# A change to a kernel

A Trainium2 kernel in raw Bass. Each change is traced through the code before it is run; then its result is given, and at the end why.

## The inputs

From the reference program:

~~~python
D_MODEL = 2048
BATCH = 1
SEQ = 256
DEPTH = 1
DEC_BATCH = 8
DEC_SEQ = 4
PAST_LEN = 1024
PAGE_SIZE = 128
HEAD_DIM = 128
N_MIX_HEADS = D_MODEL // HEAD_DIM
MEM_HEADS = 4
FOX_HEADS = (N_MIX_HEADS - MEM_HEADS) // 2
HGRN_HEADS = N_MIX_HEADS - MEM_HEADS - FOX_HEADS
FOX_W = FOX_HEADS * HEAD_DIM
HGRN_W = HGRN_HEADS * HEAD_DIM
MEM_W = MEM_HEADS * HEAD_DIM
MIX_W = FOX_W + HGRN_W + MEM_W
IN_W = 3 * FOX_W + FOX_HEADS + 4 * HGRN_W + MEM_W
MEM_TOKENS = 256
Q_BLOCK = 128
HGRN_CHUNK = 64
N_GROUPS = 4
EXPERTS_PER_GROUP = 8
N_EXPERTS = N_GROUPS * EXPERTS_PER_GROUP
EXPERT_FF = D_MODEL // 4
TOP_K = 2
MOE_BLOCK = 128
EPS = 1e-6
FOX_FORGET_BIAS = 2.0
kernel_name = 'hymba_fox_hgrn2_hier_moe_step'
~~~

The reference program's inputs, by name, type and shape:

~~~text
x_prompt: float32 [1, 256, 2048]
x_sample: float32 [8, 4, 2048]
cache_fox_k: float32 [1, 80, 128, 6, 128]
cache_fox_v: float32 [1, 80, 128, 6, 128]
cache_fox_logf: float32 [1, 80, 128, 6]
cache_mem_k: float32 [1, 8, 256, 4, 128]
cache_mem_v: float32 [1, 8, 256, 4, 128]
state_hgrn: float32 [1, 8, 6, 128, 128]
page_table: int32 [8, 8]
mem_prompt: float32 [1, 256, 2048]
g_attn_norm: float32 [1, 2048]
w_in: float32 [1, 2048, 5894]
b_fox_f: float32 [1, 6]
g_fox_q: float32 [1, 128]
g_fox_k: float32 [1, 128]
lb_logits: float32 [2, 768]
g_hgrn_out: float32 [1, 128]
g_mem_norm: float32 [1, 2048]
w_mem_kv: float32 [1, 2048, 1024]
g_mem_q: float32 [1, 128]
g_mem_k: float32 [1, 128]
w_out: float32 [1, 2048, 2048]
g_ffn_norm: float32 [1, 2048]
w_router_group: float32 [1, 2048, 4]
b_router_group: float32 [1, 4]
w_router_expert: float32 [1, 2048, 32]
b_router_expert: float32 [1, 32]
w_gate_e: float32 [1, 32, 2048, 512]
w_up_e: float32 [1, 32, 2048, 512]
w_down_e: float32 [1, 32, 512, 2048]
~~~

## The kernel

This version passes the check below. Parts that the changes do not touch are left out, as marked.

~~~python
from contextlib import ExitStack
import concourse.bass as bass
from concourse import mybir
D = 2048
P = 128
KC = D // P
SEQ = 256
NB, NL = 8, 4
NS = NB * NL
T = SEQ + NS
TILES = [(0, P), (P, P), (SEQ, NS)]
MEM = 256
HF, HG, HM = 6, 6, 4
FW, MW = HF * P, HM * P
IN_W = 7 * FW + HF + MW
FF_COL = 3 * FW
NPG, PG = 8, 128
POOL = 80
# ... lines 19 to 22 left out
NE, NG, EPG = 32, 4, 8
# ... lines 24 to 28 left out
HQ, HFG, HI, HGT, FQ, FK, FV, MQ = 0, 6, 12, 18, 24, 30, 36, 42
NBLK = 46
NN = HF + HF + HM + HM + HG
SLOTS = 32
XQ = P // SLOTS
QUADS = NE // XQ
GROUPS = 6
FRONT = 4480
# ... lines 37 to 39 left out
def build(nc, x_prompt, x_sample, cache_fox_k, cache_fox_v, cache_fox_logf, cache_mem_k, cache_mem_v,
# ... lines 41 to 47 left out
    ds = bass.ds
# ... lines 49 to 52 left out
    w_out_d = w_out[0].rearrange("(k p) n -> p k n", p=P)
# ... lines 54 to 58 left out
    w_rg_d = w_router_group[0].rearrange("(k p) n -> p k n", p=P)
    w_re_d = w_router_expert[0].rearrange("(k p) n -> p k n", p=P)
# ... lines 61 to 63 left out
    v_pages = cache_fox_v[0].rearrange("g t h d -> g t (h d)")
    ctx = ExitStack()
    with ctx:
# ... lines 67 to 69 left out
        def sem(name):
            return ctx.enter_context(nc.semaphore(name))
        ident = sb("ident", [P, P])
        ones = sb("ones", [P, P])
# ... lines 74 to 85 left out
        one_t = sb("one_t", [P, 1])
        lbw = sb("lbw", [P, 6, HG])
        gq = sb("gq", [P, 5])
        ssq = sb("ssq", [P, 8])
        rstd = sb("rstd", [P, 8])
        b_f = sb("b_f", [HF, 1])
        G_ATT, G_MEM, G_FFN = cols[:, 0:KC], cols[:, KC:2 * KC], cols[:, 2 * KC:3 * KC]
# ... lines 93 to 95 left out
        arena = sb("arena", [P, 45888])
        def view(off, *dims):
            n = 1
            for d in dims:
                n *= d
            a = arena[:, off:off + n]
            if len(dims) == 2:
                return a.rearrange("p (a b) -> p a b", b=dims[1])
            if len(dims) == 3:
                return a.rearrange("p (a b c) -> p a b c", b=dims[1], c=dims[2])
            return a
        RAW = 0
        CAT = RAW + NBLK * T
        MRAW = CAT + KC * T
        MTOK = MRAW + 8 * MEM
        TOK = MTOK + 2 * 1024
        WORK = TOK + 9 * FW
        raw = view(RAW, NBLK, T)
# ... lines 114 to 117 left out
        cat = view(CAT, KC, T)
# ... lines 119 to 121 left out
        ktok, vtok = (view(TOK + n * 3 * FW, 3, FW) for n in range(2))
# ... lines 123 to 135 left out
        front = sb("front", [P, FRONT])
# ... lines 137 to 154 left out
        s_in = [view(MTOK + n * NB * P, NB, P) for n in range(2)]
        ktil = in_front(P, 3, P)
        parity = sb("parity", [P, 2])
# ... lines 158 to 166 stand in the diff
        mk_in = view(MRAW, 2, MW)
# ... lines 168 to 177 stand in the diff
        HSC = TOK + 3 * D
        UNIT5 = HSC + 3 * D
        YT = UNIT5 + UNIT
        FREE = YT + KC * T
# ... lines 182 to 196 left out
        hT = view(FREE, FB, P)
        hS = view(FREE + FB * P, FFW)
# ... lines 199 to 206 stand in the diff
            nonlocal LATE
            n = 1
            for d in dims:
                n *= d
            LATE += n
            assert LATE <= LATE_END
            return view(LATE - n, *dims)
        logits = late(3, NG + NE)
        b_rt = late(NG + NE)[0:1]
# ... lines 216 to 218 left out
        c1g = late(3, NE)
        slot_of = late(3, NE)
        iota1 = late(SLOTS)
# ... lines 222 to 230 stand in the diff
        g_hT = view(HSC, FB, T)
        gbc = view(HSC + FB * T, T)
        gcol = view(FREE, 3, P)
# ... lines 234 to 237 left out
        PARTS = [(t, c) for t in range(3) for c in range(4)]
        LAST_PARTS = [(t, c) for c in range(4) for t in range(3)]
# ... lines 240 to 245 stand in the diff
            t, c, m = HTF[f]
            return PS[:, 4 * (f % 2), :].rearrange("p (c t) -> p c t", c=m)[:, :, 0:TILES[t][1]]
        q_fox = sb("q_fox", [P, HF * 36])
        q_mem = sb("q_mem", [P, HM, 32])
# ... lines 250 to 255 left out
        ptab_row = sb("ptab_row", [1, NB * NPG], i32)
# ... lines 257 to 267 left out
        after_page = sb("after_page", [NB * HF, NPG])
        sq = in_front(P, 2, T)
        hn_r = in_front(P, T)
# ... lines 271 to 276 stand in the diff
        cols_set = sem("cols_set")
        gains_set = sem("gains_set")
# ... lines 279 to 290 left out
        hn_sum = sem("hn_sum")
# ... lines 292 to 311 left out
        out_done = sem("out_done")
# ... lines 313 to 320 stand in the diff
        h_rstd = sem("h_rstd")
        h_scl = sem("h_scl")
        ht_filled = sem("ht_filled")
# ... lines 324 to 330 stand in the diff
        unit_in = [sem(f"unit_in{n}") for n in range(6)]
        group_in = unit_in[0:3]
        moe_prep = sem("moe_prep")
# ... lines 334 to 336 left out
        overflow_set = sem("overflow_set")
# ... lines 338 to 344 stand in the diff
        xg_drained = sem("xg_drained")
# ... lines 346 to 384 left out
        gate_done = sem("gate_done")
# ... lines 386 to 395 left out
        pa_out = sem("pa_out")
# ... lines 397 to 400 left out
        kt_filled = sem("kt_filled")
        kt_act = sem("kt_act")
        kt_dve = sem("kt_dve")
        q_clear = sem("q_clear")
        q_set = sem("q_set")
        d_scored = sem("d_scored")
        v_in, V_IN0 = (v_loaded, s_loaded[0]), (0, 16 * HG // 2)
# ... lines 408 to 413 left out
        d_ot = sem("d_ot")
        d_t = sem("d_t")
        d_tc = sem("d_tc")
        d_pv = sem("d_pv")
        d_out = sem("d_out")
        dve_step = sem("dve_step")
        NORM = [(mem_tok_in[:, 0], P, 3), (mem_tok_in[:, 1], P, 4),
# ... lines 421 to 425 left out
        NORMS = [(raw[:, FQ + h, :], T, 0) for h in range(HF)] + [(raw[:, FK + h, :], T, 1) for h in range(2)] + \
                [(mraw[:, h, :], MEM, 3) for h in range(HM)] + [(raw[:, FK + h, :], T, 1) for h in range(2, HF)]
        NA = len(NORMS)
# ... lines 429 to 432 left out
        SUMS = [range(4 * q, 4 * q + 4) for q in range(4)] + [range(NA, NA + 4), range(NA + 4, NA + 6), range(NB0, NN)]
# ... lines 434 to 436 left out
        SPREAD = [range(4 * q, 4 * q + 4) for q in range(4)] + [range(n, n + 2) for n in (NB0, NB0 + 2, NA, NA + 2, NA + 4)]
# ... lines 438 to 451 stand in the diff
            g, w = 2 * (i // 3), i % 3
# ... lines 453 to 455 left out
        UNITS = [(True, h, qb) for h in range(HF) for qb in range(2)] + \
                [(False, h, qb) for h in range(HM) for qb in range(2)]
        NU = len(UNITS)
# ... lines 459 to 471 left out
        def _(sp):
# ... lines 473 to 514 left out
            no = 0
# ... lines 516 to 522 stand in the diff
                no += 1
            sp.wait_ge(lft_drained, 1)
            sp.dma_start(fox_logf_p[0, 0].rearrange("(a t) h -> t a h", t=P), lftok[:, 0:2, :]).then_inc(out_done, 16)
            sp.dma_start(fox_logf_s[0].rearrange("b l h -> (b l) h"), lftok[0:NS, 2, :]).then_inc(out_done, 16)
            no += 2
            sp.dma_start(ptab_row[:, :], page_table.rearrange("(a b) g -> a (b g)", a=1)).then_inc(ptrow_in, 16)
            sp.wait_ge(ptrow_in, 16)
            def load_key_page(b, g, first=False):
                page = sp.value_load(ptab_row[0:1, ds(b * NPG + g, 1)], min_val=0, max_val=POOL - 1)
                if not first:
                    sp.wait_ge(kt_filled, b * KU + (3 * (g // 2) + 3 - KU))
                sp.dma_start(kpage[g], k_pages[ds(page, 1)].rearrange("g t n -> t (g n)")).then_inc(k_in[g], 16)
            def load_mem_keys(b, first=False):
                if not first:
                    sp.wait_ge(kt_filled, b * KU)
# ... lines 538 to 571 stand in the diff
                             src[ds(p * XQ + x, 1), g % 2].rearrange("e p k n -> p (e k) n")).then_inc(group_in[g % 3], 16)
# ... lines 573 to 580 left out
            def ring_loads(p, last=False):
# ... lines 582 to 592 left out
                if last:
# ... lines 594 to 610 stand in the diff
                for x in (0, 2, 3, 1):
# ... lines 612 to 617 left out
            def expert_loads(e, first=False):
                for c in range(2):
# ... lines 620 to 627 left out
                    for q in range(2):
                        sp.dma_start(wu_u[c][:, 8 * q:8 * q + 8, :],
                                     w_up_r[ds(e, 1), q, :, :, cols].rearrange("e p k n -> p (e k) n")).then_inc(unit_in[2 * c + 1], 16)
                for c in range(2):
# ... lines 632 to 634 left out
                    sp.dma_start(wd_u[c], w_down_d[ds(e, 1), :, :, cols].rearrange("e p k n -> p (e k) n")).then_inc(unit_in[4 + c], 16)
# ... lines 636 to 642 stand in the diff
                sp.wait_ge(part_added, (QUADS + NE) * NPART)
            for n, (t, c) in enumerate(LAST_PARTS):
                w = TILES[t][1]
                sp.wait_ge(part_added, (QUADS - 1) * NPART + n + 1)
                sp.dma_start(y_tok_d[t][:, c * 512:(c + 1) * 512], h_tok[0:w, t, c * 512:(c + 1) * 512]).then_inc(h_out, 16)
            sp.wait_ge(h_out, 16 * NPART)
        @block.gpsimd
        def _(pool):
# ... lines 651 to 719 left out
            states_out(HG - 1)
            pool.wait_ge(stp_out, 16 * HG)
            for n in range(2):
# ... lines 723 to 747 stand in the diff
            act.wait_ge(consts_set, 5)
            act.wait_ge(ssq_clear, 1)
            for group in ((0, 1), (2, 3, 4)):
                for n in group:
                    src, m, c = NORM[n]
# ... lines 753 to 760 left out
                for n in group:
                    src, m, c = NORM[n]
# ... lines 763 to 927 left out
            def key_out(b, i):
                act.wait_ge(kt_filled, b * KU + (i + 1))
                dst = key_unit(i)[1]
# ... lines 931 to 937 left out
            def probs_out(b):
                act.wait_ge(d_t, b + 1)
                act.activation(dprobT[:, 3:5, :], PS[:, 5, 0:MEM].rearrange("p (a r) -> p a r", r=P), ACT.Copy).then_inc(d_tc, 1)
            def outputs_out(b):
                act.wait_ge(d_pv, b + 1)
# ... lines 943 to 948 stand in the diff
                act.wait_ge(d_scored, b + 1)
                for i in range(0, KU, 2):
# ... lines 951 to 953 left out
                        decode_exp(b)
# ... lines 955 to 977 stand in the diff
            def scale_rows(t, w):
                act.activation(by_half(h_scaled[0:w, t, :]), in_halves(h_tok[0:w, t, :]), ACT.Copy,
# ... lines 980 to 1009 left out
        def _(dve):
# ... lines 1011 to 1238 left out
            dve.memset(q_fox[:, :], 0.0).then_inc(q_clear, 1)
            dve.memset(q_mem[:, :, :], 0.0).then_inc(q_clear, 1)
            dve.tensor_copy(same_row.rearrange("p (a r) -> p a r", a=4),
                            strip_sum[:, :].rearrange("p (a r) -> p a r", a=1).to_broadcast([P, 4, 32])).then_inc(q_clear, 1)
            dve.wait_ge(q_clear, 3)
# ... lines 1244 to 1253 stand in the diff
                dve.tensor_copy(dst, PS[:, key_bank(b, i), :].rearrange("p (h t) -> p h t", h=dst.shape[1])).then_inc(kt_dve, 1)
            def decode_max(b):
                dve.wait_ge(d_scored, b + 1)
                dve.tensor_reduce(part_max[:, :], PS[:, 4, 0:256 + NS], AX.X, ALU.max, negate=True).then_inc(d_max, 1)
                dve.tensor_reduce(nmax[:, 3:4], PS[:, 5, 0:MEM], AX.X, ALU.max, negate=True).then_inc(d_max, 1)
# ... lines 1259 to 1287 left out
            for b in range(NB):
# ... lines 1289 to 1291 left out
                for i in range(1, KU, 2):
# ... lines 1293 to 1298 left out
                        if b:
                            heads_out(b - 1)
# ... lines 1301 to 1338 stand in the diff
            el = logits[:, :, NG:NG + NE].rearrange("p t (g e) -> p t g e", g=NG)
            def bc(a, n):
                return a.to_broadcast([P, 3, n])
            first = rw[:, :, 40:48]
            for n in range(EPG):
                ins = dve.memset(first[:, :, n:n + 1], float(EPG - n))
# ... lines 1345 to 1364 left out
            for n, o in enumerate((o1, o2)):
                c = choice[:, :, n, :].rearrange("p t (g e) -> p t g e", g=NG)
                for g in range(NG):
                    ins = dve.tensor_tensor(c[:, :, g, :], o, bc(g1[:, :, g:g + 1], EPG), ALU.mult)
# ... lines 1369 to 1376 left out
            for t, (t0, w) in enumerate(TILES):
                ins = dve.tensor_tensor(slot_of[0:w, t, :], chosen[0:w, t, :], PS[0:w, 5, t * NE:(t + 1) * NE], ALU.mult)
# ... lines 1379 to 1405 left out
            def pair_dve(p, first=False, last=False):
# ... lines 1407 to 1409 left out
                for t in range(3):
                    ins = dve.tensor_tensor(pick_gate[:, t, :, :], pick_tok[:, t, :, :],
# ... lines 1412 to 1443 left out
            n_past = dve.value_load(overflow[0:1, 0:1], min_val=0, max_val=2 * T)
            with dve.If(n_past > 0):
                dve.wait_ge(part_added, QUADS * NPART)
# ... lines 1447 to 1453 stand in the diff
                for n, s in enumerate((hs_done, md_filled)):
                    dve.memset(rw[:, :, n:n + 1], 0.0).then_inc(s, 1)
                with dve.Fori(0, NE) as e:
                    dve.wait_ge(g_filled, e + QUADS)
                    dve.tensor_copy(gcol[:, :, :], over[:, :, ds(e, 1)].to_broadcast([P, 3, P])).then_inc(gcol_set, 1)
# ... lines 1459 to 1472 left out
        def _(pe):
# ... lines 1474 to 1477 left out
            def tokens_transposed(f):
                n, c, m = FILLS[f]
                src, w, _ = NORM[n]
# ... lines 1481 to 1758 left out
            pe.wait_ge(pa_out, NU)
            def key_in(b, i):
                pages = key_unit(i)[0]
                for g in pages:
# ... lines 1763 to 1770 stand in the diff
                    elif pages:
                        src = kpage[pages[a % 2]][:, (4 + a // 2) * P:(5 + a // 2) * P]
                    else:
                        h = 2 * (i - 12) + a // 2
                        src = mk_in[:, a % 2, h * P:(h + 1) * P]
                    last = pe.transpose(PS[:, key_bank(b, i), a * P:(a + 1) * P], src, ident[:, :])
                last.then_inc(kt_filled, 1)
            def strip(j):
                return slice(32 * j, 32 * j + 32)
            def decode_scores(b):
# ... lines 1781 to 1788 left out
                for h in range(HF):
                    for j in range(4):
                        pe.matmul(PS[strip(j), 4, 0:256], q_fox[:, 32 * h:32 * h + 32], keysT[:, h, 256 * j:256 * j + 256],
                                  start=(h == 0), stop=False)
                for j in range(4):
# ... lines 1794 to 1800 stand in the diff
                    pe.matmul(PS[strip(j), 4, 256:256 + NS], rep, no_keys[:, :], start=True, stop=True)
                for j in range(HM):
                    last = pe.matmul(PS[strip(j), 5, 0:MEM], q_mem[:, j, :], mkeysT[:, j, :], start=True, stop=True)
                last.then_inc(d_scored, 1)
# ... lines 1805 to 1820 left out
            def decode_values(b):
                pe.wait_ge(d_tc, b * 2 + 2)
                pe.wait_ge(v_in[b % 2], V_IN0[b % 2] + 128 * (b // 2 + 1))
                pe.wait_ge(mv_loaded, MV0 + 16 * (b + 1))
                if b:
                    pe.wait_ge(d_out, b)
# ... lines 1827 to 1836 stand in the diff
                        last = pe.matmul(PS[strip(j), 7, 256:384], dprobT[:, 3 + a, strip(j)], mv_in[:, a, j * P:(j + 1) * P],
                                         start=(a == 0), stop=(a == 1))
                last.then_inc(d_pv, 1)
            def decode_heads(b):
                pe.wait_ge(d_oc, b + 1)
                pe.wait_ge(d_rcp, b + 1)
                for h in range(HF):
# ... lines 1844 to 1849 stand in the diff
            for b in range(NB):
                for i in range(KU):
# ... lines 1852 to 1855 left out
                    if i == 4:
# ... lines 1857 to 1907 stand in the diff
                o = PS[0:w, 5, t * NE:(t + 1) * NE]
                for a in range(t):
                    pe.matmul(o, ones[:, 0:w], chosen[:, a, :], start=(a == 0), stop=False)
# ... lines 1911 to 1920 left out
            def scatter(p, parts, last_pair=False):
                for n in parts:
# ... lines 1923 to 1930 left out
                    t0, w = TILES[t]
                    pe.matmul(PS[0:w, 2 + n % 4, :], gate_slot[:, t0:t0 + w], yslot[:, c * 512:(c + 1) * 512],
                              start=True, stop=True).then_inc(part_filled, 1)
            def pair_pe(p, first=False, last_pair=False):
# ... lines 1935 to 1969 left out
                for k in range(FB):
                    if last_pair and k >= 2:
                        src = hS[:, k * P:(k + 1) * P]
                    else:
                        src = hS[:, :].rearrange("p (q f k) -> p q k f", q=2, k=2)[:, k // 2, k % 2, :]
# ... lines 1975 to 2017 left out
            n_past = pe.value_load(overflow[0:1, 0:1], min_val=0, max_val=2 * T)
# ... lines 2019 to 2030 stand in the diff
                        last = pe.matmul(PS[:, 6, t0:t0 + w], gcol[0:w, t, :], ident[0:w, 0:w], start=True, stop=True)
# ... lines 2032 to 2045 left out
                    for n, (u, t, c) in enumerate(GPARTS):
# ... lines 2047 to 2049 left out
                        t0, w = TILES[t]
# ... lines 2051 to 2056 left out
N_ROWS_OUT = 8
# ... lines 2058 to 2079 left out
~~~

## The check

Each version is built for the chip and then run in the instruction-level simulator with its race detector on. The run must end, and the outputs must be finite and agree with the reference within bounds. A version can fail by a data race, a semaphore race, a deadlock, NaN or inf, wrong values, a read of memory that it has not written, or a refusal by the build. The simulator fills memory that was never written with NaN and refuses most reads of bytes that still belong to an earlier tile.

## Change 1, to the kernel above

~~~diff
--- before.py
+++ after.py
@@ -158,9 +158,15 @@
         strip_sum = sb("strip_sum", [P, 32])
         probs = view(RAW, 2, SEQ)
         probsT = view(RAW + 2 * SEQ, 2, 2, P)
-        kpage = [view(TOK + (6 + g) * FW, FW) for g in range(3)] + [view(RAW + 1024 + g * FW, FW) for g in range(5)]
-        vpage = [[view(WORK + (4 + g) * FW, FW) for g in range(NPG)],
-                 [view(MTOK + 5 * MEM + g * FW, FW) for g in range(6)] + [view(RAW + FV * T + g * FW, FW) for g in range(2)]]
+        K_EARLY = 5
+        kpage = [view(RAW + 4096, FW), view(RAW + FV * T, FW), view(RAW + FV * T + FW, FW), front[:, 0:FW], front[:, 1504:1504 + FW]] + \
+                [view(RAW + 4096 + g * FW, FW) for g in (1, 2, 3)]
+        VRING = 12
+        vring = [view(WORK + s * FW, FW) for s in range(VRING)]
+        def vpage(b, g):
+            return vring[(NPG * b + g) % VRING]
+        vnew = view(TOK + 8 * FW, FW)
+        qk_new = view(RAW, 16, NS)
         keysT = view(WORK + 12 * FW, HF, PAST)
         dprob = view(WORK + 12 * FW + HF * PAST, 256 + NS)
         same_row = view(WORK + 12 * FW + HF * PAST + 256 + NS, P)
@@ -168,10 +174,10 @@
         mv_in = view(MRAW + 2 * MW, 2, MW)
         mkeysT = view(MRAW + 4 * MW, HM, MEM)
         mprob = view(MRAW + 4 * MW + HM * MEM, MEM)
-        dprobT = view(4864, 5, P)
-        dout = view(4864 + 5 * P, FW + P)
-        wo_slot = [view(o, KC, 256) for o in (RAW, WORK, WORK + 4096)]
-        attnT = view(WORK + 16384, 2, T)
+        dprobT = view(MTOK + 1280, 5, P)
+        dout = view(RAW + MQ * T, FW + P)
+        wo_hgrn = [view(o, HG, 512) for o in (RAW + 1024, RAW + 7168)]
+        wo_rest = [view(o, HF + HM, 512) for o in (RAW + 1024, WORK + 9472, WORK, WORK + 9472)]
         h_tok = view(TOK, 3, D)
         UNIT = 4096
         LATE, LATE_END = 5 * UNIT, TOK
@@ -199,8 +205,8 @@
         pick_tok = view(PICKS, 3, XQ, SLOTS)
         pick_gate = view(PICKS + 3 * P, 3, XQ, SLOTS)
         ahead = view(YT + KC * P, UNIT)
-        w_rt = view(FREE, KC, NG + NE)
-        xgain = view(FREE + KC * (NG + NE), 2, T)
+        w_rt = view(WORK + 14592, KC, NG + NE)
+        hT_blk = [view(WORK + 14592 + KC * (NG + NE) + n * 512, 512) for n in range(2)]
         gate_slot = view(FREE + 2 * FB * P, T)
         g_ffn_r = sb("g_ffn_r", [P, KC])
         def late(*dims):
@@ -222,9 +228,8 @@
         over = late(3, NE)
         chosen = over
         n_over = late(2)
-        lgT = xgain[0:NG + NE, 0, :]
-        ssq_part = late(3, KC)
-        sq_out = late(P)
+        ssq_part = late(3, 4)
+        sq_out = view(WORK + 14592 + KC * (NG + NE) + 1024, 512)
         b_all = late(NG + NE)
         overflow = sb("overflow", [P, 1], i32)
         g_xnT = view(YT, KC, T)
@@ -240,6 +245,9 @@
         GPARTS = [(u, t, c) for u in range(2) for t in range(3) for c in range(2)]
         NPART = len(PARTS)
         assert NPART == len(GPARTS)
+        WO_TILES = [(n, t) for n in range(4) for t in ((0, 1, 2) if n == 0 else (2, 0, 1))]
+        NWO = len(WO_TILES)
+        WO_K = [k for k in range(KC) if not 6 <= k < 12]
         HTF = [(t, c, 4) for t in range(2) for c in range(0, KC, 4)] + [(2, 0, KC)]
         HT_FILLS = len(HTF)
         def ht_out(f):
@@ -271,6 +279,7 @@
         row_of = sb("row_of", [P, 35])
         sq_of = [raw[:, HI + n, :] for n in range(6)] + [sq[:, n, :] for n in range(2)]
         PS = ctx.enter_context(nc.psum_tensor("PS", [P, 8, 512], f32))
+        logits_ps = [PS[:, n, 0:NG + NE] for n in (4, 7, 2)]
         consts_set = sem("consts_set")
         rows_in = sem("rows_in")
         cols_filled = sem("cols_filled")
@@ -313,8 +322,8 @@
         wo_in = [sem(f"wo_in{n}") for n in range(3)]
         x_again = sem("x_again")
         wo_filled = sem("wo_filled")
-        wo_drained = sem("wo_drained")
-        at_filled = sem("at_filled")
+        fill_done = sem("fill_done")
+        fill_added = sem("fill_added")
         h_added = sem("h_added")
         rt_in = sem("rt_in")
         h_ssq = sem("h_ssq")
@@ -324,7 +333,6 @@
         ht_drained = sem("ht_drained")
         lg_filled = sem("lg_filled")
         bias_filled = sem("bias_filled")
-        lgT_set = bias_filled
         rt_sub = sem("rt_sub")
         rt_exp = sem("rt_exp")
         gates_set = sem("gates_set")
@@ -338,7 +346,7 @@
         h_out = sem("h_out")
         ff_filled = sem("ff_filled")
         units_used = sem("units_used")
-        last_in, LAST_IN0 = wo_in + [x_again], (48, 48, 32, 48)
+        last_in, LAST_IN0 = wo_in + [x_again], (64, 64, 64, 48)
         picked_set = sem("picked_set")
         pg_set = sem("pg_set")
         xg_filled = sem("xg_filled")
@@ -438,14 +446,17 @@
         def by_token_fills(dst, b0):
             return [(dst[0:n, t, h0 * P:(h0 + m) * P], n, [raw[:, b0 + h, t0:t0 + n] for h in range(h0, h0 + m)])
                     for t, (t0, n) in enumerate(TILES) for h0, m in ((0, 4), (4, 2))]
+        def values_fills():
+            return [(vnew[0:n, d[0]:d[1]] if n == NS else dst, n, srcs)
+                    for (dst, n, srcs), d in zip(by_token_fills(vtok, FV), [(0, 512), (512, 768)] * 3)]
         def memory_fills(h0):
             return [(mtok[:, t, h0 * P:(h0 + 4) * P], P, [mraw[:, h, t * P:(t + 1) * P] for h in range(h0, h0 + 4)]) for t in range(2)]
-        TOKF = memory_fills(4) + memory_fills(0) + by_token_fills(ktok, FK)[0:2] + by_token_fills(vtok, FV) + by_token_fills(ktok, FK)[2:6]
+        TOKF = memory_fills(4) + memory_fills(0) + by_token_fills(ktok, FK)[0:2] + values_fills() + by_token_fills(ktok, FK)[2:6]
         NTF = len(TOKF)
         TOKB = [6, 7] * 6 + [7] * 4
         KU = 14
         def key_bank(b, i):
-            return (2 * b + i) % 4
+            return i % 2
         def key_unit(i):
             if i >= 12:
                 return [], mkeysT[:, 2 * (i - 12):2 * (i - 12) + 2, :]
@@ -516,7 +527,7 @@
             sp.wait_ge(tk_drained, NTF)
             for dst_p, dst_s, src in ((fox_k_p, fox_k_s, ktok), (fox_v_p, fox_v_s, vtok)):
                 sp.dma_start(dst_p[0, 0].rearrange("(a t) h d -> t a (h d)", t=P), src[:, 0:2, :]).then_inc(out_done, 16)
-                sp.dma_start(dst_s[0].rearrange("b l h d -> (b l) (h d)"), src[0:NS, 2, :]).then_inc(out_done, 16)
+                sp.dma_start(dst_s[0].rearrange("b l h d -> (b l) (h d)"), src[0:NS, 2, :] if src is ktok else vnew[0:NS, :]).then_inc(out_done, 16)
                 no += 2
             for dst, c in ((mem_k_p, 0), (mem_v_p, 512)):
                 sp.dma_start(dst[0, 0].rearrange("(a t) h d -> t a (h d)", t=P), mtok[:, :, c:c + 512]).then_inc(out_done, 16)
@@ -538,34 +549,43 @@
                 sp.dma_start(mk_in, cache_mem_k[0][ds(b, 1)].rearrange("b (a t) h d -> t (b a) (h d)", t=P)).then_inc(mk_loaded, 16)
             sp.wait_ge(blk_filled, 50)
             sp.dma_start(wslot[0][:, :, 0:P], w_in_d[:, :, gt0 + 5 * P:gt0 + 6 * P]).then_inc(w_in_slot[0], 16)
-            for g in range(6):
+            def load_wo_hgrn(n):
+                sp.dma_start(wo_hgrn[n % 2], w_out_d[:, 6:12, n * 512:(n + 1) * 512]).then_inc(wo_in[n % 2], 16)
+            def load_wo_rest(n, landed):
+                sp.dma_start(wo_rest[n][:, 0:HF, :], w_out_d[:, 0:HF, n * 512:(n + 1) * 512]).then_inc(landed, 16)
+                sp.dma_start(wo_rest[n][:, HF:HF + HM, :], w_out_d[:, 12:16, n * 512:(n + 1) * 512]).then_inc(landed, 16)
+            for g in range(K_EARLY):
                 load_key_page(0, g, True)
-            sp.wait_ge(hn_sum, len(SUMS))
-            for g in (6, 7):
-                load_key_page(0, g, True)
+            load_wo_hgrn(0)
             sp.wait_ge(pa_out, NU)
             load_mem_keys(0, True)
-            with sp.Fori(0, NB - 1) as i:
-                for g in range(NPG):
-                    load_key_page(i + 1, g)
-                load_mem_keys(i + 1)
-            sp.wait_ge(kt_filled, NB * KU)
-            sp.dma_start(wo_slot[0], w_out_d[:, :, 0:256]).then_inc(wo_in[0], 16)
-            sp.wait_ge(d_pv, NB)
-            sp.wait_ge(d_ot, NB)
-            for n in (1, 2):
-                sp.dma_start(wo_slot[n], w_out_d[:, :, n * 256:(n + 1) * 256]).then_inc(wo_in[n], 16)
+            sp.wait_ge(gate_done, 2)
+            for g in range(K_EARLY, NPG):
+                load_key_page(0, g, True)
             assert no == N_ROWS_OUT
             sp.wait_ge(out_done, 16 * no)
             for t, (t0, n) in enumerate(TILES):
                 sp.dma_start(h_tok[0:n, t, :], x_tok_d[t]).then_inc(x_again, 16)
-            sp.dma_start(b_rt[:, 0:NG], b_router_group).then_inc(rt_in, 16)
-            sp.dma_start(b_rt[:, NG:NG + NE], b_router_expert).then_inc(rt_in, 16)
-            sp.dma_start(w_rt[:, :, 0:NG], w_rg_d).then_inc(rt_in, 16)
-            sp.dma_start(w_rt[:, :, NG:NG + NE], w_re_d).then_inc(rt_in, 16)
-            for n in range(3, 8):
-                sp.wait_ge(wo_filled, 2 * (n - 2))
-                sp.dma_start(wo_slot[n % 3], w_out_d[:, :, n * 256:(n + 1) * 256]).then_inc(wo_in[n % 3], 16)
+            for g in range(4):
+                load_key_page(1, g)
+            load_wo_hgrn(1)
+            for g in range(4, NPG):
+                load_key_page(1, g)
+            load_mem_keys(1)
+            for b in range(2, NB):
+                for g in range(NPG):
+                    load_key_page(b, g)
+                load_mem_keys(b)
+                if b in (4, 6):
+                    sp.wait_ge(fill_done, b - 2)
+                    load_wo_hgrn(b // 2)
+            sp.wait_ge(kt_filled, NB * KU)
+            sp.wait_ge(fill_done, 6)
+            load_wo_rest(0, wo_in[2])
+            sp.wait_ge(d_scored, NB)
+            load_wo_rest(1, wo_in[0])
+            sp.wait_ge(d_pv, NB)
+            load_wo_rest(2, wo_in[1])
             def load_unit(p, g, x):
                 src = (w_gate_r, w_up_r, w_down_r)[g // 2]
                 sp.dma_start(group_unit(g, x).rearrange("p (k n) -> p k n", n=src.shape[4]),
@@ -594,17 +614,20 @@
                     load_last_columns()
             def load_first(g, x):
                 sp.dma_start(group_unit(g, x).rearrange("p (k n) -> p k n", n=FFW), w_gate_r[x, g]).then_inc(group_in[g % 3], 16)
-            for x in range(2):
-                load_first(0, x)
+            load_first(0, 2)
             load_first(1, 3)
-            sp.wait_ge(wo_filled, 12)
-            load_first(0, 2)
-            sp.wait_ge(wo_filled, 14)
+            sp.wait_ge(d_ot, NB)
+            sp.wait_ge(fill_done, NB)
+            load_first(0, 1)
+            sp.wait_ge(wo_filled, 3)
+            load_first(0, 0)
             load_first(0, 3)
-            sp.wait_ge(h_added, 3 * KC)
+            sp.wait_ge(wo_filled, 6)
+            load_wo_rest(3, wo_in[2])
+            sp.wait_ge(wo_filled, NWO)
             for x in (0, 2):
                 load_first(1, x)
-            sp.wait_ge(lg_filled, KC + 1)
+            sp.wait_ge(lg_filled, NWO)
             sp.dma_start(ahead.rearrange("p (k n) -> p k n", n=FFW), w_gate_r[1, 1]).then_inc(group_in[1], 16)
             sp.wait_ge(units_used, 1)
             for g in range(2, GROUPS):
@@ -636,7 +659,7 @@
             sp.wait_ge(overflow_set, 1)
             n_past = sp.value_load(overflow[0:1, 0:1], min_val=0, max_val=2 * T)
             with sp.If(n_past > 0):
-                sp.wait_ge(ht_filled, KC + HT_FILLS)
+                sp.wait_ge(ht_filled, NWO + HT_FILLS)
                 expert_loads(0, True)
                 with sp.Fori(0, NE - 1) as e:
                     expert_loads(e + 1)
@@ -723,25 +746,30 @@
                 pool.wait_ge(sts_out[n], 16 * HG // 2)
             pool.wait_ge(ptrow_in, 16)
             pool.wait_ge(blk_filled, NFILL)
-            def load_values(b, par):
-                for g in range(NPG):
-                    page = pool.value_load(ptab_row[0:1, ds(b * NPG + g, 1)], min_val=0, max_val=POOL - 1)
-                    pool.dma_start(vpage[par][g], v_pages[ds(page, 1)].rearrange("g t n -> t (g n)")).then_inc(v_in[par], 16)
+            def load_values(b, g):
+                used = NPG * b + g - VRING
+                if used >= 0 and (g == 0 or used % NPG == 0):
+                    pool.wait_ge(d_pv, used // NPG + 1)
+                page = pool.value_load(ptab_row[0:1, ds(b * NPG + g, 1)], min_val=0, max_val=POOL - 1)
+                pool.dma_start(vpage(b, g), v_pages[ds(page, 1)].rearrange("g t n -> t (g n)")).then_inc(v_in[b % 2], 16)
             def load_mem_values(b):
                 pool.dma_start(mv_in, cache_mem_v[0][ds(b, 1)].rearrange("b (a t) h d -> t (b a) (h d)", t=P)).then_inc(mv_loaded, 16)
-            load_values(0, 0)
-            pool.wait_ge(pa_out, NU)
-            load_mem_values(0)
-            pool.wait_ge(out_done, 16 * N_ROWS_OUT)
-            load_values(1, 1)
-            with pool.Fori(0, (NB - 2) // 2) as i:
-                for u in range(2):
-                    pool.wait_ge(d_pv, i * 2 + (u + 1))
-                    load_mem_values(i * 2 + (u + 1))
-                    load_values(i * 2 + (u + 2), u)
-            pool.wait_ge(d_pv, NB - 1)
-            load_mem_values(NB - 1)
-            pool.wait_ge(wo_drained, KC)
+            for b in range(NB):
+                for g in range(NPG):
+                    load_values(b, g)
+                    if g == 3 and b:
+                        pool.wait_ge(d_pv, b)
+                        load_mem_values(b)
+                if b == 0:
+                    pool.wait_ge(pa_out, NU)
+                    load_mem_values(0)
+            pool.wait_ge(d_pv, NB)
+            pool.wait_ge(d_ot, NB)
+            pool.dma_start(b_rt[:, 0:NG], b_router_group).then_inc(rt_in, 16)
+            pool.dma_start(b_rt[:, NG:NG + NE], b_router_expert).then_inc(rt_in, 16)
+            pool.dma_start(w_rt[:, :, 0:NG], w_rg_d).then_inc(rt_in, 16)
+            pool.dma_start(w_rt[:, :, NG:NG + NE], w_re_d).then_inc(rt_in, 16)
+            pool.wait_ge(wo_filled, 9)
             pool.memset(h_scaled[:, 2, :], 0.0).then_inc(consts_set, 1)
         @block.scalar
         def _(act):
@@ -943,6 +971,7 @@
                 if b:
                     act.wait_ge(d_ot, b)
                 act.activation(dout, PS[:, 6:8, :].rearrange("p a b -> p (a b)")[:, 0:FW + P], ACT.Copy).then_inc(d_oc, 1)
+            act.wait_ge(out_done, 16 * N_ROWS_OUT)
             for i in range(0, KU, 2):
                 key_out(0, i)
             for b in range(NB):
@@ -955,23 +984,18 @@
                     if i == 10:
                         probs_out(b)
                 outputs_out(b)
-            def block_squares(n):
-                act.wait_ge(h_added, 3 * n + 3)
-                for t, (t0, w) in enumerate(TILES):
-                    if n or t:
-                        act.wait_ge(h_ssq, 3 * n + t)
-                    act.activation(sq_out[0:w, :], h_tok[0:w, t, n * P:(n + 1) * P], ACT.Square,
-                                   accum_out=ssq_part[0:w, t, n:n + 1]).then_inc(h_ssq, 1)
+            act.activation(ssq[:, 0:1], one_t[:, :], ACT.Sqrt)
             act.wait_ge(moe_prep, 1)
-            for n in range(KC):
-                act.wait_ge(wo_filled, n + 1)
-                if n >= 2:
-                    act.wait_ge(at_filled, n - 1)
-                act.activation(attnT[:, n % 2, :], PS[:, n % 2, 0:T], ACT.Copy).then_inc(wo_drained, 1)
-                if n >= 2:
-                    block_squares(n - 2)
-            block_squares(KC - 2)
-            block_squares(KC - 1)
+            for m, (n, t) in enumerate(WO_TILES):
+                w = TILES[t][1]
+                act.wait_ge(ht_filled, m + 1)
+                if m >= 2:
+                    act.wait_ge(lg_filled, m - 1)
+                act.activation(hT_blk[m % 2][:, 0:4 * w], PS[:, 5 + m % 2, 0:4 * w], ACT.Copy).then_inc(ht_drained, 1)
+                if m:
+                    act.wait_ge(h_ssq, m)
+                act.activation(sq_out[0:w, :], h_tok[0:w, t, n * 512:(n + 1) * 512], ACT.Square,
+                               accum_out=ssq_part[0:w, t, n:n + 1]).then_inc(h_ssq, 1)
             act.wait_ge(h_rstd, 1)
             act.activation(rstd[:, 5:8], ssq[:, 5:8], ACT.Sqrt, bias=eps_t[:, :], scale=1.0 / D).then_inc(h_rstd, 1)
             act.wait_ge(h_rstd, 3)
@@ -1244,10 +1268,26 @@
             dve.wait_ge(hn_done, NN)
             dve.wait_ge(sig_done, 1)
             dve.tensor_tensor(cat[:, 6:6 + HG, :], cat[:, 6:6 + HG, :], raw[:, HGT:HGT + HG, :], ALU.mult).then_inc(gate_done, 1)
+            dve.wait_ge(pa_out, NU)
+            dve.tensor_copy(qk_new[:, 0:2 * HF, :], raw[:, FQ:FQ + 2 * HF, SEQ:T])
+            dve.tensor_copy(qk_new[:, 2 * HF:2 * HF + HM, :], raw[:, MQ:MQ + HM, SEQ:T]).then_inc(gate_done, 1)
+            dve.wait_ge(gate_done, 2)
+            dve.wait_ge(out_done, 16 * N_ROWS_OUT)
             def queries(b):
-                q = slice(SEQ + b * NL, SEQ + (b + 1) * NL)
-                dve.tensor_copy(q_fox[:, :].rearrange("p (h c) -> p h c", c=36)[:, :, 0:NL], raw[:, FQ:FQ + HF, q])
-                dve.tensor_copy(q_mem[:, :, 0:NL], raw[:, MQ:MQ + HM, q]).then_inc(q_set, 1)
+                q = slice(b * NL, (b + 1) * NL)
+                dve.tensor_copy(q_fox[:, :].rearrange("p (h c) -> p h c", c=36)[:, :, 0:NL], qk_new[:, 0:HF, q])
+                dve.tensor_copy(q_mem[:, :, 0:NL], qk_new[:, 2 * HF:2 * HF + HM, q]).then_inc(q_set, 1)
+            def filler_added(b):
+                n, t = divmod(b, 2)
+                o = h_tok[:, t, n * 512:(n + 1) * 512]
+                if b == 0:
+                    dve.wait_ge(x_again, 48)
+                dve.wait_ge(fill_done, b + 1)
+                if t:
+                    for j in range(4):
+                        s = h_tok[0:NS, 2, n * 512 + j * P:n * 512 + (j + 1) * P]
+                        dve.tensor_tensor(s, s, PS[32 * j:32 * j + 32, 3, n * P:(n + 1) * P], ALU.add)
+                dve.tensor_tensor(o, o, PS[:, 2, :], ALU.add).then_inc(fill_added, 1)
             def key_out(b, i):
                 dve.wait_ge(kt_filled, b * KU + (i + 1))
                 dst = key_unit(i)[1]
@@ -1301,38 +1341,34 @@
                     if i == 9:
                         probs_out(b)
                         decode_sums(b)
+                filler_added(b)
             heads_out(NB - 1)
-            def block_gain(n):
-                dve.wait_ge(ht_filled, n + 1)
-                if n >= 2:
-                    dve.wait_ge(lg_filled, n - 1)
-                dve.tensor_scalar(xgain[:, n % 2, :], PS[:, 5 + n % 2, 0:T], G_FFN[:, n:n + 1], None, ALU.mult).then_inc(ht_drained, 1)
             dve.wait_ge(d_ot, NB)
             dve.memset(gates[:, :, :], 0.0)
             step(dve.memset(logits[:, :, :], 0.0))
             dve.memset(ssq_part[:, :, :], 0.0).then_inc(moe_prep, 1)
-            dve.wait_ge(x_again, 48)
-            for n in range(KC):
-                dve.wait_ge(at_filled, n + 1)
-                for t, (t0, w) in enumerate(TILES):
-                    o = h_tok[0:w, t, n * P:(n + 1) * P]
-                    dve.tensor_tensor(o, o, PS[0:w, 2 + n % 2, t * P:(t + 1) * P], ALU.add).then_inc(h_added, 1)
-                if n == 2:
-                    dve.wait_ge(bias_filled, 1)
-                    dve.tensor_copy(b_all, PS[:, 7, 0:NG + NE])
-                if n:
-                    block_gain(n - 1)
-            block_gain(KC - 1)
-            dve.wait_ge(lg_filled, KC)
-            dve.tensor_copy(lgT, PS[0:NG + NE, 4, 0:T]).then_inc(lgT_set, 1)
-            dve.wait_ge(h_ssq, 3 * KC)
+            dve.wait_ge(rt_in, 64)
+            dve.tensor_tensor(w_rt, w_rt, G_FFN.rearrange("p (k a) -> p k a", a=1).to_broadcast([P, KC, NG + NE]), ALU.mult).then_inc(gate_done, 1)
+            dve.wait_ge(bias_filled, 1)
+            dve.tensor_copy(b_all, PS[:, 2, 64:64 + NG + NE])
+            for m, (n, t) in enumerate(WO_TILES):
+                dve.wait_ge(wo_filled, m + 1)
+                if t < 2:
+                    o = h_tok[:, t, n * 512:(n + 1) * 512]
+                    ins = dve.tensor_tensor(o, o, PS[:, t, :], ALU.add)
+                else:
+                    for j in range(4):
+                        o = h_tok[0:NS, 2, n * 512 + j * P:n * 512 + (j + 1) * P]
+                        ins = dve.tensor_tensor(o, o, PS[32 * j:32 * j + 32, 3, n * P:(n + 1) * P], ALU.add)
+                ins.then_inc(h_added, 1)
+            dve.wait_ge(h_ssq, NWO)
             dve.tensor_reduce(ssq[:, 5:8], ssq_part[:, :, :], AX.X, ALU.add).then_inc(h_rstd, 1)
             dve.wait_ge(h_rstd, 2)
             dve.reciprocal(rstd[:, 5:8], rstd[:, 5:8]).then_inc(h_rstd, 1)
             dve.wait_ge(h_rstd, 3)
-            dve.wait_ge(lg_filled, KC + 1)
+            dve.wait_ge(lg_filled, NWO)
             for t, (t0, w) in enumerate(TILES):
-                ins = dve.scalar_tensor_tensor(out=logits[0:w, t, :], in0=PS[0:w, 7, 64 + t * 64:64 + t * 64 + NG + NE],
+                ins = dve.scalar_tensor_tensor(out=logits[0:w, t, :], in0=logits_ps[t][0:w],
                                                scalar=rstd[0:w, 5 + t:6 + t], in1=b_all[0:w, :], op0=ALU.mult, op1=ALU.add)
             step(ins)
             gl = logits[:, :, 0:NG]
@@ -1447,7 +1483,7 @@
                 for f in range(HT_FILLS):
                     t, c, m = HTF[f]
                     t0, w = TILES[t]
-                    dve.wait_ge(ht_filled, KC + f + 1)
+                    dve.wait_ge(ht_filled, NWO + f + 1)
                     dve.tensor_tensor(g_xnT[:, c:c + m, t0:t0 + w], ht_out(f),
                                       g_ffn_r[:, c:c + m].rearrange("p (c a) -> p c a", a=1).to_broadcast([P, m, w]),
                                       ALU.mult).then_inc(ht_drained, 1)
@@ -1763,8 +1799,8 @@
                     pe.wait_ge(k_in[g], b * 16 + (32 if g < 5 else 16))
                 if not pages:
                     pe.wait_ge(mk_loaded, b * 16 + 16)
-                if b or i >= 4:
-                    pe.wait_ge((kt_act, kt_dve)[i % 2], b * (KU // 2) + (i // 2 - 1))
+                if b or i >= 2:
+                    pe.wait_ge((kt_act, kt_dve)[i % 2], b * (KU // 2) + i // 2)
                 for a in range(4):
                     if len(pages) == 1:
                         src = kpage[pages[0]][:, a * P:(a + 1) * P]
@@ -1794,7 +1830,7 @@
                     pe.matmul(PS[strip(j), 4, 0:256], sel_b, decay[:, 256 * j:256 * j + 256], start=False, stop=True)
                 new = PS[strip(0), 4, 256:256 + NS]
                 for h in range(HF):
-                    pe.matmul(new, q_fox[:, 32 * h:32 * h + 32], raw[:, FK + h, SEQ:T], start=(h == 0), stop=False)
+                    pe.matmul(new, q_fox[:, 32 * h:32 * h + 32], qk_new[:, HF + h, :], start=(h == 0), stop=False)
                 pe.matmul(new, sel_b, decay[:, PAST:KEYS], start=False, stop=False)
                 pe.matmul(new, rep, causal4[:, b, :], start=False, stop=True)
                 for j in range(1, 4):
@@ -1827,10 +1863,10 @@
                 for a in range(2):
                     for n, (c, w) in enumerate(((0, 512), (512, 256))):
                         for j in range(4):
-                            pe.matmul(PS[strip(j), 6 + n, 0:w], dprobT[:, a, strip(j)], vpage[b % 2][2 * j + a][:, c:c + w],
+                            pe.matmul(PS[strip(j), 6 + n, 0:w], dprobT[:, a, strip(j)], vpage(b, 2 * j + a)[:, c:c + w],
                                       start=(a == 0), stop=(a == 1 and j // 2 != n))
                 for j, (n, c, w) in enumerate(((0, 0, 256), (0, 256, 256), (1, 512, 128), (1, 640, 128))):
-                    pe.matmul(PS[strip(j), 6 + n, c - 512 * n:c - 512 * n + w], dprobT[0:NS, 2, strip(0)], vtok[0:NS, 2, c:c + w],
+                    pe.matmul(PS[strip(j), 6 + n, c - 512 * n:c - 512 * n + w], dprobT[0:NS, 2, strip(0)], vnew[0:NS, c:c + w],
                               start=False, stop=True)
                 for a in range(2):
                     for j in range(HM):
@@ -1844,6 +1880,65 @@
                     pe.matmul(PS[:, 7, 384 + NL * h:384 + NL * (h + 1)], dout[:, h * P:(h + 1) * P], mix[:, h, :], start=True, stop=True)
                 pe.matmul(PS[:, 7, 384 + NL * HF:384 + NL * (HF + HM)], dout[:, FW:FW + P],
                           mix[:, HF:HF + HM, :].rearrange("p h t -> p (h t)"), start=True, stop=True).then_inc(d_ot, 1)
+            def hgrn_prompt(b, k):
+                n, t = divmod(b, 2)
+                if k == 0:
+                    pe.wait_ge(wo_in[n % 2], 16 * (n // 2 + 1))
+                    if b:
+                        pe.wait_ge(fill_added, b)
+                last = pe.matmul(PS[:, 2, :], cat[:, 6 + k, t * P:(t + 1) * P], wo_hgrn[n % 2][:, k, :], start=(k == 0), stop=(k == HG - 1))
+                if k == HG - 1:
+                    last.then_inc(fill_done, 1)
+            def hgrn_sample(b, k):
+                n = b // 2
+                for j in range(4):
+                    pe.matmul(PS[strip(j), 3, n * P:(n + 1) * P], cat[:, 6 + k, SEQ:T], wo_hgrn[n % 2][:, k, j * P:(j + 1) * P],
+                              start=(k == 0), stop=(k == HG - 1))
+            def filler(b, i):
+                if i % 2 and i < 12:
+                    hgrn_prompt(b, i // 2)
+                if i in (1, 5, 9):
+                    hgrn_sample(b, 3 * (b % 2) + i // 4)
+            WO_IN = [(wo_in[2], 32), (wo_in[0], 64), (wo_in[1], 64), (wo_in[2], 64)]
+            def rest_prompt(n, t, ks):
+                for k in ks:
+                    if t == 0 and k == 0:
+                        pe.wait_ge(*WO_IN[n])
+                    if n and k == 0:
+                        pe.wait_ge(h_added, WO_TILES.index((n - 1, t)) + 1)
+                    last = pe.matmul(PS[:, t, :], cat[:, WO_K[k], t * P:(t + 1) * P], wo_rest[n][:, k, :],
+                                     start=(k == 0), stop=(k == HF + HM - 1))
+                    if k == HF + HM - 1:
+                        last.then_inc(wo_filled, 1)
+            def rest_sample(n):
+                pe.wait_ge(*WO_IN[n])
+                if n:
+                    pe.wait_ge(h_added, WO_TILES.index((n - 1, 2)) + 1)
+                for k in range(HF + HM):
+                    for j in range(4):
+                        last = pe.matmul(PS[strip(j), 3, n * P:(n + 1) * P], cat[:, WO_K[k], SEQ:T], wo_rest[n][:, k, j * P:(j + 1) * P],
+                                         start=(k == 0), stop=(k == HF + HM - 1))
+                last.then_inc(wo_filled, 1)
+            def tile_transposed(m):
+                n, t = WO_TILES[m]
+                w = TILES[t][1]
+                pe.wait_ge(h_added, m + 1)
+                if m >= 2:
+                    pe.wait_ge(ht_drained, m - 1)
+                for c in range(4):
+                    last = pe.transpose(PS[:, 5 + m % 2, c * w:(c + 1) * w], h_tok[0:w, t, n * 512 + c * P:n * 512 + (c + 1) * P], ident[0:w, 0:w])
+                last.then_inc(ht_filled, 1)
+            def tile_logits(m):
+                n, t = WO_TILES[m]
+                w = TILES[t][1]
+                pe.wait_ge(ht_drained, m + 1)
+                if m == 0:
+                    pe.wait_ge(gate_done, 3)
+                for c in range(4):
+                    last = pe.matmul(logits_ps[t][0:w], hT_blk[m % 2][:, c * w:(c + 1) * w], w_rt[:, 4 * n + c, :],
+                                     start=(n == 0 and c == 0), stop=(n == 3 and c == 3))
+                last.then_inc(lg_filled, 1)
+            pe.wait_ge(gate_done, 2)
             for i in range(KU):
                 key_in(0, i)
             decode_scores(0)
@@ -1857,51 +1952,35 @@
                         max_spread(b)
                     if i == 10:
                         probs_in(b)
+                    filler(b, i)
+                    if b + 1 == NB and i < HF + HM:
+                        rest_prompt(0, 0, (i,))
                 decode_values(b)
                 if b + 1 < NB:
                     decode_scores(b + 1)
+                else:
+                    rest_prompt(0, 1, range(HF + HM))
                 decode_heads(b)
-            def by_token(n):
-                pe.wait_ge(wo_drained, n + 1)
-                if n >= 2:
-                    pe.wait_ge(h_added, 3 * (n - 1))
-                for t, (t0, w) in enumerate(TILES):
-                    last = pe.transpose(PS[0:w, 2 + n % 2, t * P:(t + 1) * P], attnT[:, n % 2, t0:t0 + w], ident[:, :])
-                last.then_inc(at_filled, 1)
-            def block_transposed(n):
-                pe.wait_ge(h_added, 3 * n + 3)
-                if n >= 2:
-                    pe.wait_ge(ht_drained, n - 1)
-                for t, (t0, w) in enumerate(TILES):
-                    last = pe.transpose(PS[:, 5 + n % 2, t0:t0 + w], h_tok[0:w, t, n * P:(n + 1) * P], ident[0:w, 0:w])
-                last.then_inc(ht_filled, 1)
-            def block_logits(n):
-                pe.wait_ge(ht_drained, n + 1)
-                last = pe.matmul(PS[0:NG + NE, 4, 0:T], w_rt[:, n, :], xgain[:, n % 2, :], start=(n == 0), stop=(n == KC - 1))
-                last.then_inc(lg_filled, 1)
-            pe.wait_ge(d_out, NB)
-            for n in range(KC + 3):
-                if n < KC:
-                    pe.wait_ge(wo_in[(n // 2) % 3], 16 * (n // 6 + 1))
-                    if n >= 2:
-                        pe.wait_ge(wo_drained, n - 1)
-                    for k in range(KC):
-                        c = (n % 2) * P
-                        last = pe.matmul(PS[:, n % 2, 0:T], wo_slot[(n // 2) % 3][:, k, c:c + P], cat[:, k, :], start=(k == 0), stop=(k == KC - 1))
-                    last.then_inc(wo_filled, 1)
-                if n == 2:
-                    pe.wait_ge(rt_in, 64)
-                    pe.matmul(PS[:, 7, 0:NG + NE], ones[0:1, :], b_rt, start=True, stop=True).then_inc(bias_filled, 1)
-                if 1 <= n <= KC:
-                    by_token(n - 1)
-                if 2 <= n <= KC + 1:
-                    block_transposed(n - 2)
-                if n >= 3:
-                    block_logits(n - 3)
-            pe.wait_ge(lgT_set, 2)
-            for t, (t0, w) in enumerate(TILES):
-                last = pe.transpose(PS[0:w, 7, 64 + t * 64:64 + t * 64 + NG + NE], lgT[:, t0:t0 + w], ident[0:NG + NE, 0:NG + NE])
-            last.then_inc(lg_filled, 1)
+            pe.wait_ge(rt_in, 64)
+            pe.wait_ge(fill_added, NB)
+            pe.matmul(PS[:, 2, 64:64 + NG + NE], ones[0:1, :], b_rt, start=True, stop=True).then_inc(bias_filled, 1)
+            def advance(m):
+                tile_transposed(m)
+                if m:
+                    tile_logits(m - 1)
+            pe.wait_ge(moe_prep, 1)
+            rest_sample(0)
+            advance(0)
+            for n in range(1, 4):
+                rest_sample(n)
+                advance((1, 5, 8)[n - 1])
+                for t in range(2):
+                    rest_prompt(n, t, range(5))
+                    advance(((2, 4), (6, 7), (9, 10))[n - 1][t])
+                    rest_prompt(n, t, range(5, HF + HM))
+                    if (n, t) in ((1, 0), (3, 1)):
+                        advance(3 if n == 1 else 11)
+            tile_logits(NWO - 1)
             pe.wait_ge(moe_prep, 2)
             pe.matmul(PS[:, 5, 128:128 + SLOTS], ones[:, :], tri_le[:, 0:SLOTS], start=True, stop=True)
             for t, (t0, w) in enumerate(TILES):
@@ -2019,12 +2098,12 @@
             with pe.If(n_past > 0):
                 for f, (t, c, m) in enumerate(HTF):
                     if f >= 2:
-                        pe.wait_ge(ht_drained, KC + f - 1)
+                        pe.wait_ge(ht_drained, NWO + f - 1)
                     w = TILES[t][1]
                     for a in range(m):
                         last = pe.transpose(ht_out(f)[:, a, :], h_scaled[0:w, t, (c + a) * P:(c + a + 1) * P], ident[0:w, 0:w])
                     last.then_inc(ht_filled, 1)
-                pe.wait_ge(ht_drained, KC + HT_FILLS)
+                pe.wait_ge(ht_drained, NWO + HT_FILLS)
                 with pe.Fori(0, NE) as e:
                     pe.wait_ge(gcol_set, e + 1)
                     for t, (t0, w) in enumerate(TILES):
~~~

### Trace

1. The diff, in order.
- Layout: `kpage` moves to RAW+4096, FV*T and `front`; `vring` has 12 slots; new `vnew`, `qk_new`; `dprobT`, `dout` move; `wo_hgrn`, `wo_rest` replace `wo_slot`.
- Router: `w_rt`, `hT_blk`, `sq_out` go to WORK+14592 and up; `ssq_part` is (3,4); `logits_ps` uses banks 4, 7, 2.
- Semaphores: `fill_done` and `fill_added` are new; `wo_drained`, `at_filled`, `lgT_set` go; `LAST_IN0` is (64,64,64,48).
- `values_fills`; `key_bank` becomes i % 2.
- SP: `hn_sum` wait dropped, output weights loaded in pieces, unrolled page loop, new `load_first` order.
- Pool: ring loads, router loads, `wo_filled` 9.
- ACT, DVE, PE: fillers in banks 2 and 3, tiles in banks 0, 1, 3, transposes in banks 5 and 6, offsets NWO.

2. Addresses. T=288, CAT=13248, MRAW=17856, MTOK=19904, TOK=21952, WORK=28864. FV=36 gives FV*T=10368. `kpage`: 4096..4864, 10368..11136, 11136..11904, two in `front`, then 4864..7168. `wo_hgrn`: 1024..4096 and 7168..10240. `dout`: 12096..12992. These do not overlap each other. The top, `sq_out`, ends at WORK+16704=45568, inside 45888.

3. Key banks. Unit i uses bank i % 2, reused from unit i-2. The PE waits for b*7 + i//2 on the engine of that parity. For b=0, i=2 that is 1; for b=1, i=0 it is 7, all of batch 0 on ACT. The count is right.

4. Value ring. b=1, g=0..3 take slots 8..11. b=1, g=4 has used=0 and waits `d_pv` 1, then overwrites slots 0..3. b=2, g=0 has used=4, again `d_pv` 1; g=4 has used=8, `d_pv` 2. Because batch b+2 starts only after `d_pv` b+1, the counts of `v_in[b%2]` cannot mix. Slots 0..3 at WORK..WORK+3072 are now loaded before `pa_out`, where the old code began at WORK+4*FW. The owner of those bytes during the prompt phase is in left-out lines; open.

5. Fillers. For b=0..7, `hgrn_prompt` runs k=0..5 at i=1..11 in bank 2, and samples run at i=1,5,9 in bank 3. Could the DVE read bank 3 while the PE writes it? `fill_done` comes at i=11, after the last sample, and the next batch begins with `pe.wait_ge(fill_added, b)`. The Trainium skill's PSUM page says matmuls complete in program order, so the increment covers the samples. A `start` clears the bits of its bank and quadrant, but the column groups n of bank 3 follow each other, so no partial sum is open then.

6. Weight semaphores. `wo_in[0]` gets n=0 (16), n=2 (32), `wo_rest[1]` (64); `wo_in[1]` likewise with `wo_rest[2]`; `wo_in[2]` gets 32, then 64. `WO_IN` matches, as does `LAST_IN0`. `load_wo_hgrn(2)` comes after `fill_done` 2 and `load_wo_hgrn(3)` after 4, when the old slot's two batches are finished. `wo_rest[0]`, 1024..6144, waits for `kt_filled` 112 and `fill_done` 6. `wo_rest[1]` at WORK+9472..14592 lies in `keysT` and waits `d_scored` NB. `wo_rest[3]` reuses it after `wo_filled` 6.

7. Tail deadlock? `wo_filled` 1, 2, 3 are (0,0), (0,1), (0,2), as in `WO_TILES`. `rest_sample(1)` needs `h_added` 3, available from those. `advance(3)` needs `h_added` 4, from `rest_sample(1)`; `advance(6)` needs 7, from `rest_sample(2)`; `advance(11)` needs 12, after `rest_prompt(3, 1, ...)` finishes. Each producer is queued earlier on the PE, so no cycle shows.

8. Banks there. The bias in bank 2 is read before the DVE's first `h_added`, while the first logits write into bank 2, m=2, waits through `h_added` 3. Bank 0 in the last batch has no `key_in`. Clean. The DVE adds take one SBUF and one PSUM input, so the limit of one PSUM tensor input is kept.

9. Prompt buffers reused. `qk_new` at 0..512 covers `probs`; `dve.wait_ge(pa_out, NU)` precedes. Pages 5..7 cover HGT and part of FQ; `sp.wait_ge(gate_done, 2)` precedes. Pages 1 and 2 cover raw values; `tk_drained` NTF covers their transposes. `h_tok` ends at TOK+6144, exactly where `vnew` begins, and its loads follow `out_done`. Good.

10. Page 0 and `wo_hgrn[0]`. `sq_of = [raw[:, HI + n, :] for n in range(6)] + [sq...]` lies at 3456..5184 plus `front`. Old pages 6 and 7, at 3328..4096 and 4096..4864, were exactly those touching it, and they waited `sp.wait_ge(hn_sum, len(SUMS))`. Now page 0 takes 4096..4864, and `wo_hgrn[0]` takes 1024..4096, both issued before `pa_out` and `gate_done` 2. The waits left are `tk_drained`, `lft_drained`, `ptrow_in` and `blk_filled` 50.

11. Does one of those imply `hn_sum`? `tk_drained` needs the key heads, norms below NA=16. `SUMS` has further groups from NA to NN=26, whose squares also need buffers. At `blk_filled` 50, SP still has to load the last gate columns, so projection is unfinished, and `hn_done` NN is awaited much later by the DVE. No printed line shows the last sums ordered before these DMAs. The index from norm to `sq_of` is left out; with eight buffers and ten late norms, use of the six HI blocks is likely.

12. `front[:, 0:FW]` and `front[:, 1504:2272]` are also loaded then, and `sq` and `hn_r` come from `in_front`. Their offsets are left out, so only a further suspicion stands. The DMA queue offers no order against ACT, DVE or PE; the Trainium skill's overview of the architecture says the engines synchronize only through semaphores.

13. Weighing. The decode and tail protocols close. The exposed place is the removed `hn_sum` wait, with 4096..4864 and 3456..4096 written by DMA while late norm squares may be written or read. A hidden chain could still cover it. The likeliest outcome is a data race reported there, ahead of any wrong value; the margin over a pass is modest.

Verdict before the run: it fails with a data race (chance of passing: 45 in 100).

### Result

The version passed the check. It also gave the right result on a Trainium2 chip.

## Why change 1 passed

A near version failed with a data race:

~~~text
RaceCondition: Single-core race (core 0)
READ(arena) without proper synchronization with prior op WRITE(arena) which is DVE instruction #836, but this READ is only synchronized with DVE instructions through #835.
Prior Instruction I-4642 : DVE TensorCopy wait:S[d_ot]>=8 out=[dt.float32@arena_set+13532:[[45888, 128], [288, 6], [1, 4]]] in=[dt.float32@PS_set+3968:[[4096, 128], [1, 24]]] 
Current Instruction I-8629 :  PE Matmult wait:S[wo_in2]>=32 out=[dt.float32@PS_set+1536:[[4096, 32], [1, 128]]] in=[dt.float32@arena_set+1024:[[45888, 128], [1, 128]], dt.float32@arena_set+13504:[[45888, 128], [1, 32]]] start_tensor_calc=True stop_tensor_calc=False tile_size=(128, 32) tile_position=(0, 0) 
~~~

From that version to this one:

~~~diff
--- before.py
+++ after.py
@@ -1969,4 +1969,5 @@
                 if m:
                     tile_logits(m - 1)
+            pe.wait_ge(moe_prep, 1)
             rest_sample(0)
             advance(0)
~~~

The most fragile place is `rest_sample(0)`. It reads `cat[:, WO_K[k], SEQ:T]`, the sample columns that the DVE fills with `heads_out(NB - 1)` after `d_ot` reaches 8. The old `pe.wait_ge(d_out, NB)` was removed with the old block loop. What remains before it on the PE, `pe.wait_ge(fill_added, NB)`, is too early: on the DVE `filler_added(b)` stands before `heads_out(NB - 1)`. The added `pe.wait_ge(moe_prep, 1)` closes this, because its increment sits on the `ssq_part` memset, which the DVE issues after the head copies.

The near version lacked only that line. Its message names DVE TensorCopy I-4642, out at arena 13532 = 13248 + 256 + 28, the columns of batch 7 in `cat` blocks 0 to 5. The reader is PE Matmult I-8629, which reads arena 13504 (32 columns, so 13532 is inside) and weights at 1024 (`wo_rest[0]`), and writes PSUM 1536 (bank 3). The DVE is known only through #835, likely the last `fill_added` add, and the write is #836. The prompt tiles `rest_prompt(0, 0, ...)` and `rest_prompt(0, 1, ...)` read only columns below 256, so they may run earlier. The rule, that engines meet only through semaphores, is a skill page's; the pair is the message's.

The trace in hindsight. Step 10 gives the addresses and the dropped wait correctly; steps 11 and 13 went wrong in what they drew from it. Step 11 says "use of the six HI blocks is likely": a possible overlap of `wo_hgrn[0]` and page 0 with `sq_of` was made into the verdict, although no printed line shows a late norm using those bytes at that time. The run reported no race there. The fault seen was only a missing proof, so it could not carry a forecast of a data race.

The place never visited is the removed `pe.wait_ge(d_out, NB)`. Step 1 does not list it, and steps 6 to 8 check the tail only for weights, banks and cycles, not for who last writes `cat[:, WO_K[k], SEQ:T]`. Printed lines settle it: `heads_out(NB - 1)`, then the `moe_prep` memset, then `pe.wait_ge(moe_prep, 1)`.

Step 9 also leaves out that pages 5 to 7, from 4864, cover the last HI blocks too. `gate_done` 2 still precedes them.

To carry over. When a restructured loop drops a wait on the final output of a previous phase, find the last writer of each operand the new first reader takes, and check that a remaining wait is incremented after that write on the writer's queue, not just before it.
